# A change to a kernel

A Trainium2 kernel in raw Bass. Each change is traced through the code before it is run; then its result is given, and at the end why.

## The inputs

From the reference program:

~~~python
D_MODEL = 1024
BATCH = 1
SEQ = 512
DEPTH = 1
CONV_CH = D_MODEL
CONV_WIDTH = 31
HEAD_DIM = 64
N_Q_HEADS = D_MODEL // HEAD_DIM
N_KV_HEADS = N_Q_HEADS // 8
GROUP = N_Q_HEADS // N_KV_HEADS
WINDOW = 128
ROT_DIM = HEAD_DIM // 4
ROPE_THETA = 500000.0
W_CONV_COLS = 2 * CONV_CH
W_Q_COLS = N_Q_HEADS * HEAD_DIM
W_KV_COLS = N_KV_HEADS * HEAD_DIM
W_GATE_COLS = 2 * D_MODEL
IN_COLS = W_CONV_COLS + W_Q_COLS + 2 * W_KV_COLS + W_GATE_COLS
N_EXPERTS = 32
TOP_K = 4
D_EXPERT = D_MODEL
SWIGLU_LIMIT = 7.0
SWIGLU_ALPHA = 1.702
EXPERT_BLOCK = 128
RMS_EPS = 1e-5
LN_EPS = 1e-5
kernel_name = "hybrid_conformer_swa_sink_moe_block"
F32 = jnp.float32
_drawn_inputs = setup_inputs
def setup_inputs(seed: int = 0) -> dict:
    key = jax.random.key(seed)
    ks = jax.random.split(key, 20)
    L, D, C, E, F = DEPTH, D_MODEL, CONV_CH, N_EXPERTS, D_EXPERT
    nrm = lambda k, shape, fan: jax.random.normal(k, shape, F32) * (fan ** -0.5)
    x = jax.random.normal(ks[0], (BATCH, SEQ, D), F32)
    positions = jnp.broadcast_to(jnp.arange(SEQ, dtype=jnp.int32), (BATCH, SEQ))
    return {
        "x": x,
        "positions": positions,
        "g_mix_norm": 1.0 + 0.02 * jax.random.normal(ks[1], (L, D), F32),
        "w_in": nrm(ks[2], (L, D, IN_COLS), D),
        "w_dw": nrm(ks[3], (L, CONV_WIDTH, C), CONV_WIDTH),
        "b_dw": 0.01 * jax.random.normal(ks[4], (L, C), F32),
        "g_conv_ln": 1.0 + 0.02 * jax.random.normal(ks[5], (L, C), F32),
        "b_conv_ln": 0.01 * jax.random.normal(ks[6], (L, C), F32),
        "w_conv_out": nrm(ks[7], (L, C, D), C),
        "attn_sinks": 0.5 * jax.random.normal(ks[8], (L, N_Q_HEADS), F32),
        "w_attn_out": nrm(ks[9], (L, N_Q_HEADS * HEAD_DIM, D), N_Q_HEADS * HEAD_DIM),
        "w_out": nrm(ks[10], (L, D, D), D),
        "g_ffn_norm": 1.0 + 0.02 * jax.random.normal(ks[11], (L, D), F32),
        "w_router": nrm(ks[12], (L, D, E), D),
        "b_router": 0.01 * jax.random.normal(ks[13], (L, E), F32),
        "w_mlp1": nrm(ks[14], (L, E, D, 2 * F), D),
        "b_mlp1": 0.01 * jax.random.normal(ks[15], (L, E, 2 * F), F32),
        "w_mlp2": nrm(ks[16], (L, E, F, D), F),
        "b_mlp2": 0.01 * jax.random.normal(ks[17], (L, E, D), F32),
        "g_final": 1.0 + 0.02 * jax.random.normal(ks[18], (D,), F32),
    }
def setup_inputs(seed=0):
    import zlib
    import numpy as np
    out = dict(_drawn_inputs(seed))
    spreads = {}
    factors = {'b_conv_ln': 2.803, 'attn_sinks': 5.901, 'b_mlp1': 8.0, 'b_mlp2': 8.0, 'g_final': 2.906}
    for name, (base, spread) in spreads.items():
        noise = np.random.default_rng([zlib.crc32(name.encode()), seed]).standard_normal(out[name].shape)
        drawn = base * np.exp(spread * noise) if base else spread * noise
        out[name] = __import__('jax').numpy.asarray(drawn.astype(out[name].dtype))
    for name, factor in factors.items():
        out[name] = (out[name] * factor).astype(out[name].dtype)
    return out
~~~

## The kernel

This version passes the check below. Parts that the changes do not touch are left out, as marked.

~~~python
from contextlib import ExitStack
import numpy as np
import concourse.bass as bass
from concourse import mybir
F32 = mybir.dt.float32
BF16 = mybir.dt.bfloat16
I32 = mybir.dt.int32
ALU = mybir.AluOpType
ACT = mybir.ActivationFunctionType
AX = mybir.AxisListType
P = 128
D = 1024
SEQ = 512
TT = SEQ // P
KB = D // P
TAPS = 31
HALO = TAPS - 1
CW = SEQ + HALO
HEADS = 16
KV = 2
HD = 64
WIN = 128
SCALE = HD ** -0.5
EPS = 1e-5
E = 32
TOPK = 4
CAP = 96
G = 32
NG = CAP // G
FC = 256
LIMIT = 7.0
ALPHA = 1.702
MORE = (SEQ * TOPK) // CAP
NSLOT = 4
NU = 16
C_CONV, C_Q, C_KV, C_GATE, C_COUT, C_AOUT, C_WOUT, N_CHUNK = 0, 16, 24, 28, 44, 52, 60, 68
SKIP = 27
def used(n):
    return n + 1 if isinstance(n, int) and n < SKIP else n
def loads(n):
    return n // NSLOT + 1 - (n > SKIP and n % NSLOT == SKIP % NSLOT)
K_ID, K_MEAN, K_ONE, K_ROT, K_MASK = 0, 128, 256, 384, 512
K_FREQ = K_MASK + 512
K_HALFPI = K_FREQ + 1
K_PAD = K_HALFPI + 1
K_ROW = K_PAD + NG
K_P = K_ROW + NG
K_W = K_P + 1
B_TRI, B_ONE, B_SLOT = 0, 128, 256
HOT = NG * P + CAP
B_TOK = B_SLOT + HOT
B_W = B_TOK + TT * 3
V_DW, V_BDW, V_GLN, V_BLN, V_GMIX, V_BR = 0, 248, 256, 264, 272, 280
V_W = 281
TWO_PI = 2.0 * np.pi
PI_A = 6.28125
PI_B = float(np.floor((TWO_PI - PI_A) * 2**20) / 2**20)
PI_C = float(TWO_PI - PI_A - PI_B)
ROUND = 1.5 * 2.0**23
MASKED = -1e30
UNROUTED = 4096.0
class Tensors:
    pass
class Chain:
    def __init__(self, eng, sem):
        self.eng, self.sem, self.n = eng, sem, 0
    def add(self, ins):
        ins.then_inc(self.sem, 1)
        self.n += 1
    def sync(self, back=0, base=0):
        self.eng.wait_ge(self.sem, base + self.n - back)
    def link(self, ins, base=0):
        self.add(ins)
        self.sync(0, base)
def at(ap3, i):
    return ap3[:, bass.ds(i, 1), :].rearrange("p a n -> p (a n)")
def halves(ap, n):
    return ap.rearrange("p (a n) -> p a n", n=n)
def dense_half(nc, t):
    bank = t.bank
    ident = t.kf[:, K_ID:K_ID + P]
    eps = t.eps[:, 0:1]
    with nc.Block() as block:
        @block.sync
        def _(sp):
            sp.dma_start(t.kf[:, :], t.d_kf).then_inc(t.s_const, 16)
            for q in range(4):
                sp.dma_start(t.xT[:, 2 * q:2 * q + 2, :], t.d_xT[:, 2 * q:2 * q + 2, :]).then_inc(t.s_xT[q], 16)
            for s in range(NSLOT):
                sp.dma_start(t.wring[:, s, :], t.d_dense[s]).then_inc(t.s_w[s], 16)
            with sp.Fori(1, C_KV // NSLOT) as r:
                for s in range(NSLOT):
                    sp.wait_ge(t.s_prod, (r - 1) * NSLOT + s + 1)
                    sp.dma_start(t.wring[:, s, :], t.d_dense[bass.ds(r * NSLOT + s, 1)].rearrange("a p n -> (a p) n")).then_inc(t.s_w[s], 16)
            for n in range(C_KV, C_GATE + NSLOT):
                if n != SKIP:
                    if n - NSLOT != SKIP:
                        sp.wait_ge(t.s_prod, used(n - NSLOT))
                    sp.dma_start(t.wring[:, n % NSLOT, :], t.d_dense[n]).then_inc(t.s_w[n % NSLOT], 16)
            with sp.Fori(C_GATE // NSLOT + 1, N_CHUNK // NSLOT) as r:
                for s in range(NSLOT):
                    sp.wait_ge(t.s_prod, (r - 1) * NSLOT + s)
                    sp.dma_start(t.wring[:, s, :], t.d_dense[bass.ds(r * NSLOT + s, 1)].rearrange("a p n -> (a p) n")).then_inc(t.s_w[s], 16)
            sp.wait_ge(t.s_stat, 3)
            sp.wait_ge(t.s_ln, KB)
            sp.dma_start(t.h[:, :, :], t.d_x.rearrange("(a p) d -> p a d", p=P)).then_inc(t.s_x, 16)
            sp.wait_ge(t.s_merge, 2 * KB)
            for k in range(KB):
                sp.dma_start(t.w1[:, k, :], t.d_w1[0, k * P:(k + 1) * P, :]).then_inc(t.s_w1[k], 16)
            for j in range(4):
                sp.dma_start(t.w2[:, j, :, :], t.d_w2[0, j * FC:(j + 1) * FC, :].rearrange("(a p) n -> p a n", p=P)).then_inc(t.s_w2[j], 16)
            for j in range(TT):
                sp.wait_ge(t.s_u2, j + 1)
                sp.dma_start(t.d_u2[j * P:(j + 1) * P, :], t.u2[:, j, :]).then_inc(t.s_u2out, 16)
            sp.wait_ge(t.s_list, 1)
            sp.dma_start(t.d_list, t.listcol[:, :]).then_inc(t.s_listout, 16)
            sp.wait_ge(t.s_listout, 16)
            sp.dma_start(t.lists[:, :], t.d_list.rearrange("p c -> (p c)").unsqueeze(0)).then_inc(t.s_listin, 16)
            for j in range(TT):
                sp.wait_ge(t.s_acc, 2 * j + 2)
                sp.dma_start(t.d_acc[j * P:(j + 1) * P, :], t.h[:, j, :]).then_inc(t.s_accout, 16)
            sp.wait_ge(t.s_listin, 16)
            sp.wait_ge(t.s_u2out, 16 * TT)
            sp.wait_ge(t.s_accout, 16 * TT)
        @block.gpsimd
        def _(pool):
            pool.memset(t.cT[:, :, 0:HALO], 0.0).then_inc(t.s_zero, 1)
            pool.memset(t.kT[:, :, 0:WIN], 0.0).then_inc(t.s_zero, 1)
            pool.memset(t.v[:, 0, :], 0.0).then_inc(t.s_zero, 1)
            pool.wait_ge(t.s_rope, 2)
            pool.memset(t.zrow[:, :], 0.0).then_inc(t.s_zero, 1)
            pool.wait_ge(t.s_zero, 4)
            pool.dma_start(t.d_acc[SEQ:SEQ + P, :], t.zrow[:, :]).then_inc(t.s_scat, 48)
        @block.scalar
        def _(act):
# ... lines 136 to 150 left out
            with act.Fori(0, C_Q // NSLOT) as r:
                for s in range(2):
                    act.wait_ge(t.s_prod, r * 4 + s * 2 + 1)
                    act.activation(t.cT[:, bass.ds(r * 2 + s, 1), HALO:CW].rearrange("p a n -> p (a n)"), bank[2 * s][:, :], ACT.Copy).then_inc(t.s_evac, 1)
                    act.wait_ge(t.s_prod, r * 4 + s * 2 + 2)
                    act.activation(at(t.gates, r * 2 + s + KB), bank[2 * s + 1][:, :], ACT.Sigmoid).then_inc(t.s_evac, 1)
# ... lines 157 to 210 left out
        def _(pe):
            def product(out, s, rhs):
                for k in range(KB):
                    mm = pe.matmul(out, t.wring[:, s, k * P:(k + 1) * P], rhs[:, k, :], start=(k == 0), stop=(k == KB - 1))
                mm.then_inc(t.s_prod, 1)
# ... lines 216 to 240 left out
            for n in range(C_GATE, C_COUT):
                s = n % NSLOT
                pe.wait_ge(t.s_w[s], 16 * loads(n))
                pe.wait_ge(t.s_evac, n - 3 if n < C_GATE + 3 else n - NSLOT)
                product(bank[s][:, :], s, t.uT)
                i = n - C_GATE
# ... lines 247 to 359 left out
        def _(dve):
# ... lines 361 to 371 left out
            step.link(dve.tensor_scalar(t.ang[:, :], t.ang[:, :], 3.1415925, -3.1415925, ALU.min, ALU.max))
            dve.tensor_scalar(t.cos[:, :], t.ang[:, :], -1.0, None, ALU.mult).then_inc(t.s_ang, 1)
            dve.wait_ge(t.s_ang, 1)
            dve.tensor_tensor(t.cos[:, :], t.cos[:, :], t.ang[:, :], ALU.max).then_inc(t.s_ang, 1)
            dve.wait_ge(t.s_root, 1)
            step.link(dve.reciprocal(t.rstd[:, :], t.rstd[:, :]))
# ... lines 378 to 385 left out
                def tap(k):
                    return t.cT[:, bass.ds(i, 1), k:k + SEQ].rearrange("p a n -> p (a n)")
                def weight(k):
                    return t.chan[:, bass.ds(i * TAPS + V_DW + k, 1)]
# ... lines 390 to 412 left out
            for k in range(KB):
                dve.tensor_tensor(t.cv[:, k, :], t.cv[:, k, :], bank[6][:, :], ALU.subtract).then_inc(t.s_cent, 1)
            dve.wait_ge(t.s_cent, KB)
            dve.wait_ge(t.s_root, 2)
# ... lines 417 to 466 left out
            for j in range(TT):
                for c in range(2):
                    dve.tensor_tensor(t.h[:, j, c * SEQ:(c + 1) * SEQ], t.h[:, j, c * SEQ:(c + 1) * SEQ], bank[2 * j + c][:, :], ALU.add).then_inc(t.s_h, 1)
            dve.wait_ge(t.s_h, 2 * TT)
            dve.wait_ge(t.s_late, 32)
# ... lines 472 to 478 left out
            dve.wait_ge(t.s_route, 1)
            dve.tensor_scalar(t.lT[:, :], bank[4][:, 0:P], t.chan[:, V_BR:V_BR + 1], None, ALU.add).then_inc(t.s_lt, 1)
            dve.wait_ge(t.s_route, 2)
            step.link(dve.tensor_copy(t.logits[:, :, :], halves(bank[5][:, 0:P], E)))
            for j in range(TT):
                step.add(dve.max(t.top[:, j, :], t.logits[:, j, :]))
            step.sync()
            dve.tensor_scalar(t.nv1[:, :].unsqueeze(2), t.top[:, :, 0:1], -1.0, None, ALU.mult).then_inc(t.s_top, 1)
            v4 = t.top[:, :, TOPK - 1:TOPK].to_broadcast([P, TT, E])
            step.add(dve.tensor_tensor(t.sel[:, :, :], t.logits[:, :, :], v4, ALU.is_gt))
            step.link(dve.tensor_tensor(t.tie[:, :, :], t.logits[:, :, :], v4, ALU.is_equal))
            step.link(dve.tensor_reduce(t.room[:, :], t.sel[:, :, :], AX.X, ALU.add))
            step.link(dve.tensor_scalar(t.room[:, :], t.room[:, :], -1.0, float(TOPK), ALU.mult, ALU.add))
            for j in range(TT):
                step.add(dve.tensor_tensor_scan(t.rank[:, j, :], t.kf[:, K_ONE:K_ONE + E], t.tie[:, j, :], 0.0, ALU.mult, ALU.add))
# ... lines 494 to 499 left out
            step.link(dve.tensor_tensor(t.gate[:, :, :], t.gexp[:, :, :], t.sel[:, :, :], ALU.mult))
            step.link(dve.tensor_reduce(t.room[:, :], t.gate[:, :, :], AX.X, ALU.add))
            step.link(dve.reciprocal(t.room[:, :], t.room[:, :]))
            dve.tensor_tensor(t.gate[:, :, :], t.gate[:, :, :], t.room[:, :].unsqueeze(2).to_broadcast([P, TT, E]), ALU.mult).then_inc(t.s_gate, 1)
            dve.wait_ge(t.s_route, 4)
            step.link(dve.tensor_scalar(t.tie[:, :, :], t.sel[:, :, :], -UNROUTED, UNROUTED, ALU.mult, ALU.add))
            step.add(dve.tensor_tensor(t.place[:, :, :], halves(bank[6][:, 0:TT * E], E), t.tie[:, :, :], ALU.add))
            step.link(dve.tensor_copy(t.cnt[:, :], bank[7][:, 0:E]))
            step.link(dve.tensor_scalar(t.more[:, :], t.cnt[:, :], float(CAP), None, ALU.is_gt))
            for m in range(2, -(-SEQ // CAP)):
                step.link(dve.scalar_tensor_tensor(t.more[:, :], t.cnt[:, :], float(CAP * m), t.more[:, :], ALU.is_gt, ALU.add))
            step.link(dve.tensor_tensor_scan(t.run[:, :], t.kf[:, K_ONE:K_ONE + E], t.more[:, :], 0.0, ALU.mult, ALU.add))
            extra, own, before, isx = (t.tmp[:, c:c + 1] for c in range(4))
            pnum = t.kf[:, K_P:K_P + 1]
            step.link(dve.tensor_scalar(extra, pnum, float(E), None, ALU.subtract))
            step.add(dve.tensor_scalar(isx, pnum, float(E), None, ALU.is_ge))
            step.link(dve.tensor_scalar(t.below[:, :], t.run[:, :], extra, None, ALU.is_le))
            step.link(dve.tensor_reduce(own, t.below[:, :], AX.X, ALU.add))
            step.link(dve.tensor_tensor(t.below[:, :], t.below[:, :], t.more[:, :], ALU.mult))
            step.link(dve.tensor_reduce(before, t.below[:, :], AX.X, ALU.add))
            step.link(dve.tensor_scalar(own, own, float(E - 1), pnum, ALU.min, ALU.subtract))
            step.link(dve.tensor_tensor(own, own, isx, ALU.mult))
            step.add(dve.tensor_scalar(t.listcol[:, 0:1], own, pnum, None, ALU.add))
            step.link(dve.tensor_tensor(extra, extra, before, ALU.subtract))
            step.link(dve.tensor_scalar(extra, extra, 1.0, float(CAP), ALU.add, ALU.mult))
            step.link(dve.tensor_tensor(extra, extra, isx, ALU.mult))
            step.link(dve.tensor_scalar(t.listcol[:, 1:2], t.run[:, E - 1:E], float(E), None, ALU.add))
            dve.sem_inc(t.s_list, 1)
            dve.tensor_scalar(t.diag[:, :], ident, extra, None, ALU.mult).then_inc(t.s_diag, 1)
            for j in range(TT):
                step.add(dve.tensor_copy(t.bring[:, j, :, 0:3], t.kb[:, B_TOK + 3 * j:B_TOK + 3 * j + 3].unsqueeze(1).to_broadcast([P, E, 3])))
            dve.wait_ge(t.s_gate, 1)
            dve.wait_ge(t.s_route, 5)
            step.add(dve.tensor_copy(t.gT[:, :], bank[5][:, P:2 * P]))
            step.link(dve.tensor_copy(t.bring[:, :, :, 3], t.gate[:, :, :]))
            dve.sem_inc(t.s_gT, 1)
            step.link(dve.tensor_tensor(t.gate[:, :, :], t.gate[:, :, :], t.bring[:, :, :, 3], ALU.subtract))
            step.link(dve.tensor_copy(t.bring[:, :, :, 4], t.gate[:, :, :]))
            step.link(dve.tensor_tensor(t.gate[:, :, :], t.gate[:, :, :], t.bring[:, :, :, 4], ALU.subtract))
            step.link(dve.tensor_copy(t.bring[:, :, :, 5], t.gate[:, :, :]))
            for j in range(TT):
                for c in range(2):
                    dve.wait_ge(t.s_bias, 2 * j + c + 1)
                    dve.tensor_tensor(t.h[:, j, c * SEQ:(c + 1) * SEQ], t.h[:, j, c * SEQ:(c + 1) * SEQ], bank[2 * (j % 2) + c][:, :], ALU.add).then_inc(t.s_acc, 1)
            dve.wait_ge(t.s_first, 1)
            dve.tensor_copy(t.first[:, :], bank[4][:, 0:P]).then_inc(t.s_efirst, 1)
def mixture(nc, t):
    bank = t.bank
    ident = t.kf[:, K_ID:K_ID + P]
    PT, PX, PY = (5, 0, 1), (3, 4), (6, 7)
    with nc.Block() as block:
        def expert_of(eng, i):
            return eng.value_load(t.lists[0:1, bass.ds(i * 2, 1)], min_val=0, max_val=E - 1)
        def block_count(eng):
            return eng.value_load(t.lists[0:1, 1:2], min_val=E, max_val=E + MORE)
        @block.sync
        def _(sp):
            n = block_count(sp)
            with sp.Fori(0, n - 1) as i:
                e = expert_of(sp, i + 1)
                for k in range(KB):
                    sp.wait_ge(t.s_w1used, i * KB + k + 1)
                    sp.dma_start(t.w1[:, k, :], t.d_w1[bass.ds(e, 1), k * P:(k + 1) * P, :].rearrange("a p n -> (a p) n")).then_inc(t.s_w1[k], 16)
                for j in range(4):
                    sp.wait_ge(t.s_w2used, i * 4 + j + 1)
                    sp.dma_start(t.w2[:, j, :, :], t.d_w2[bass.ds(e, 1), j * FC:(j + 1) * FC, :].rearrange("e (a p) n -> p (e a) n", p=P)).then_inc(t.s_w2[j], 16)
        @block.gpsimd
        def _(pool):
            n = block_count(pool)
            def gather():
                pool.indirect_dma_start(out=t.xg[:, :], out_offset=None, in_=t.d_u2, in_offset=bass.IndirectOffsetOnAxis(ap=t.gidx[:, 0:1], axis=0)).then_inc(t.s_gather, 16)
            pool.wait_ge(t.s_gidx, 1)
            gather()
            with pool.Fori(0, n) as i:
                pool.wait_ge(t.s_gidx, i + 2)
                pool.wait_ge(t.s_xt, i * 2 + 2)
                pool.sem_inc(t.s_go, 1)
                gather()
                for g in range(NG):
                    pool.wait_ge(t.s_ysb, i * NG + g + 2)
                    pool.wait_ge(t.s_sidx, i + 1)
                    pool.sem_inc(t.s_go, 1)
                    pool.indirect_dma_start(out=t.d_acc4, out_offset=bass.IndirectOffsetOnAxis(ap=t.sidx[:, g:g + 1], axis=0), in_=t.ysb[:, g, :],
                                            in_offset=None, compute_op=ALU.add).then_inc(t.s_scat, 16)
            pool.wait_ge(t.s_gather, n * 16 + 16)
            pool.wait_ge(t.s_scat, n * 48 + 48)
        @block.scalar
        def _(act):
            n = block_count(act)
            def turn(i):
                act.wait_ge(t.s_xt, i * 2 + 1)
                act.activation(t.xe[:, 0:4, :], halves(bank[PX[0]][:, 0:4 * CAP], CAP), ACT.Copy).then_inc(t.s_xe, 1)
            act.dma_start(t.b1[:, :], t.d_b1[0]).then_inc(t.s_b1, 16)
            turn(0)
            with act.Fori(0, n) as i:
                for g in range(NG):
                    act.wait_ge(t.s_glu, i * NG + g + 1)
                    act.activation(t.sig[:, g, :], t.hb[:, g, 0:FC], ACT.Sigmoid, scale=ALPHA).then_inc(t.s_sig, 1)
                e = expert_of(act, i + 1)
                act.dma_start(t.b1[:, :], t.d_b1[bass.ds(e, 1)].rearrange("a p n -> (a p) n")).then_inc(t.s_b1, 16)
                turn(i + 1)
                act.wait_ge(t.s_scat, i * 48 + 48)
                for g in range(NG):
                    if g < NG - 1:
                        act.wait_ge(t.s_y, i * (NG - 1) + g + 1)
                    else:
                        act.wait_ge(t.s_w2used, i * 4 + 4)
                    act.activation(t.ysb[:, g, :], bank[PY[g % 2]][:, 0:FC], ACT.Copy, scale=t.sgate[:, bass.ds(i * NG + g, 1)]).then_inc(t.s_ysb, 1)
            act.wait_ge(t.s_b1, n * 16 + 16)
            act.sem_inc(t.s_go, 1)
        @block.tensor
        def _(pe):
            n = block_count(pe)
            def dispatch(i):
                e = expert_of(pe, i)
                pe.wait_ge(t.s_hot, i + 1)
                for g in range(NG):
                    for j in range(TT):
                        pe.matmul(bank[5][:, 8 * g:8 * g + 6], t.hot[:, j, g * P:(g + 1) * P], t.bring[:, j, bass.ds(e, 1), :].rearrange("p a n -> p (a n)"),
                                  start=(j == 0), stop=(j == TT - 1))
                for j in range(TT):
                    mm = pe.matmul(bank[5][0:CAP, 32:35], t.hot[:, j, NG * P:], t.bring[:, j, bass.ds(e, 1), 0:3].rearrange("p a n -> p (a n)"),
                                   start=(j == 0), stop=(j == TT - 1), tile_position=(0, 0))
                mm.then_inc(t.s_disp, 1)
            def turn(i):
                pe.wait_ge(t.s_gather, i * 16 + 16)
                for c in range(2):
                    for x in range(4):
                        k = 4 * c + x
                        mm = pe.transpose(bank[PX[c]][:, x * CAP:(x + 1) * CAP], t.xg[:, k * P:(k + 1) * P], ident[0:CAP, 0:CAP])
                    mm.then_inc(t.s_xt, 1)
            def up(k, g):
                for c in range(4):
                    cols = t.w1[:, k, :].rearrange("p (a n) -> p a n", a=2)[:, :, c * FC:(c + 1) * FC]
                    mm = pe.matmul(halves(bank[g][c * G:(c + 1) * G, :], FC), t.xe[:, k, g * G:(g + 1) * G], cols,
                                   start=(k == 0), stop=(k == KB - 1), tile_position=(0, c * G))
                return mm
            def turn_act(i, g):
                pe.wait_ge(t.s_a, i * NG + g + 1)
                for x in range(2):
                    mm = pe.transpose(bank[PT[g]][:, x * P:(x + 1) * P], t.a[:, g, x * P:(x + 1) * P], ident)
                mm.then_inc(t.s_at, 1)
            def down(i, g):
                pe.wait_ge(t.s_ae, i * NG + g + 1)
                pe.wait_ge(t.s_ysb, i * NG + (2 if g == 2 else 1))
                for b in range(4):
                    if g == 0:
                        pe.wait_ge(t.s_w2[b], i * 16 + 16)
                    for x in range(2):
                        for c in range(4):
                            mm = pe.matmul(bank[PY[g % 2]][c * G:(c + 1) * G, 0:FC], t.aT[:, g, x, b * G:(b + 1) * G], t.w2[:, b, x, c * FC:(c + 1) * FC],
                                           start=(b == 0 and x == 0), stop=(b == 3 and x == 1), tile_position=(0, c * G))
                    if g == NG - 1:
                        mm.then_inc(t.s_w2used, 1)
                if g < NG - 1:
                    mm.then_inc(t.s_y, 1)
            dispatch(0)
            turn(0)
            with pe.Fori(0, n) as i:
                pe.wait_ge(t.s_xe, i * 2 + 2)
                pe.wait_ge(t.s_hfree, i * NG + NG)
                for k in range(4):
                    pe.wait_ge(t.s_w1[k], i * 16 + 16)
                    for g in range(NG):
                        mm = up(k, g)
                    mm.then_inc(t.s_w1used, 1)
                    if k == 0:
                        pe.wait_ge(t.s_slots, i + 1)
                        dispatch(i + 1)
                for g in range(NG):
                    for k in range(4, KB):
                        if g == 0:
                            pe.wait_ge(t.s_w1[k], i * 16 + 16)
                        mm = up(k, g)
                        if g == NG - 1:
                            mm.then_inc(t.s_w1used, 1)
                    if g < NG - 1:
                        mm.then_inc(t.s_up, 1)
                pe.wait_ge(t.s_slots, i + 2)
                turn_act(i, 0)
                turn(i + 1)
                turn_act(i, 1)
                down(i, 0)
                turn_act(i, 2)
                down(i, 1)
                down(i, 2)
        @block.vector
        def _(dve):
            n = block_count(dve)
            dve.sem_inc(t.s_hfree, NG)
            dve.sem_inc(t.s_ysb, 1)
            def find(i, chain, base):
                e = expert_of(dve, i)
                for j in range(TT):
                    ins = dve.tensor_scalar(t.hot[:, j, :], t.kb[:, B_SLOT:B_SLOT + HOT], t.first[:, bass.ds(i, 1)],
                                            t.place[:, j, bass.ds(e, 1)], ALU.add, ALU.is_equal)
                    if j < TT - 1:
                        chain.add(ins)
                chain.sync(0, base)
                ins.then_inc(t.s_hot, 1)
            def slots(i, chain, base):
                dve.wait_ge(t.s_disp, i + 1)
                chain.add(dve.tensor_copy(t.slot[:, :, :], bank[5][:, 0:24].rearrange("p (a n) -> p a n", n=8)[:, :, 0:6]))
                dve.tensor_copy(t.rowf[:, 0:2], bank[5][0:CAP, 32:34]).then_inc(t.s_slots, 1)
                chain.sync(0, base)
                dve.wait_ge(t.s_slots, i + 2)
                q, r, one = (t.slot[:, :, c] for c in range(3))
                chain.add(dve.tensor_tensor(t.rowf[:, 2:3], t.rowf[:, 0:1], t.rowf[:, 1:2], ALU.add))
                chain.add(dve.tensor_tensor(q, q, r, ALU.add))
                chain.link(dve.tensor_tensor(one, one, t.kf[:, K_PAD:K_PAD + NG], ALU.mult), base)
                dve.tensor_scalar(t.gidx[:, :], t.rowf[:, 2:3], 0.25, None, ALU.mult).then_inc(t.s_gidx, 1)
                chain.add(dve.tensor_tensor(q, q, t.kf[:, K_ROW:K_ROW + NG], ALU.add))
                chain.link(dve.tensor_tensor(t.slot[:, :, 3], t.slot[:, :, 3], t.slot[:, :, 4], ALU.add), base)
                chain.link(dve.tensor_tensor(t.srow[:, bass.ds(i * NG, NG)], q, one, ALU.add), base)
                chain.link(dve.tensor_tensor(t.sgate[:, bass.ds(i * NG, NG)], t.slot[:, :, 3], t.slot[:, :, 5], ALU.add), base)
            def turn(i):
                dve.wait_ge(t.s_xt, i * 2 + 2)
                dve.tensor_copy(t.xe[:, 4:8, :], halves(bank[PX[1]][:, 0:4 * CAP], CAP)).then_inc(t.s_xe, 1)
            def gated(i, g, chain, base):
                if g < NG - 1:
                    dve.wait_ge(t.s_up, i * (NG - 1) + g + 1)
                else:
                    dve.wait_ge(t.s_w1used, i * KB + KB)
                if g == 0:
                    dve.wait_ge(t.s_b1, i * 16 + 16)
                dve.tensor_tensor(t.hb[:, g, :], bank[g][:, :], t.b1[:, :], ALU.add).then_inc(t.s_hfree, 1)
                dve.wait_ge(t.s_hfree, i * NG + g + 1 + NG)
                dve.tensor_scalar(t.hb[:, g, 0:FC], t.hb[:, g, 0:FC], LIMIT, None, ALU.min).then_inc(t.s_glu, 1)
                chain.link(dve.tensor_scalar(t.hb[:, g, FC:], t.hb[:, g, FC:], LIMIT, -LIMIT, ALU.min, ALU.max), base)
                dve.wait_ge(t.s_glu, i * NG + g + 1)
                chain.link(dve.scalar_tensor_tensor(t.a[:, g, :], t.hb[:, g, FC:], 1.0, t.hb[:, g, 0:FC], ALU.add, ALU.mult), base)
            def swiglu(i, g):
                dve.wait_ge(t.s_sig, i * NG + g + 1)
                dve.tensor_tensor(t.a[:, g, :], t.a[:, g, :], t.sig[:, g, :], ALU.mult).then_inc(t.s_a, 1)
            def turned(i, g):
                dve.wait_ge(t.s_at, i * NG + g + 1)
                dve.tensor_copy(t.aT[:, g, :, :], halves(bank[PT[g]][:, 0:2 * P], P)).then_inc(t.s_ae, 1)
            pre = Chain(dve, t.s_pre)
            dve.sem_inc(t.s_slots, 1)
            find(0, pre, 0)
            slots(0, pre, 0)
            turn(0)
            STEPS = 3 + 8 + 2 * NG
            with dve.Fori(0, n) as i:
# ... lines 744 to 746 left out
                dve.wait_ge(t.s_scat, i * 48 + 48)
                dve.tensor_copy(t.sidx[:, :], t.srow[:, bass.ds(i * NG, NG)]).then_inc(t.s_sidx, 1)
                for g in range(2):
                    gated(i, g, step, base)
# ... lines 751 to 761 left out
        def _(sp):
            sp.dma_start(t.gfin[:, :], t.d_gfin.partition_broadcast(P)).then_inc(t.s_fin, 16)
            for j in range(TT):
                sp.dma_start(t.h[:, j, :], t.d_acc[j * P:(j + 1) * P, :]).then_inc(t.s_hin[j], 16)
            for j in range(TT):
                sp.wait_ge(t.s_res, j + 1)
                sp.dma_start(t.out[j * P:(j + 1) * P, :], t.u2[:, j, :]).then_inc(t.s_out, 16)
            sp.wait_ge(t.s_out, 16 * TT)
        @block.scalar
        def _(act):
            for j in range(TT):
                act.wait_ge(t.s_hin[j], 16)
                act.activation(t.u2[:, j, :], t.h[:, j, :], ACT.Square, accum_out=t.ss[:, j:j + 1]).then_inc(t.s_fss, 1)
                act.wait_ge(t.s_fss, j + 1)
                act.activation(t.ss[:, j:j + 1], t.ss[:, j:j + 1], ACT.Sqrt, bias=t.eps[:, 0:1], scale=1.0 / D).then_inc(t.s_froot, 1)
        @block.vector
        def _(dve):
            dve.wait_ge(t.s_fin, 16)
            for j in range(TT):
                dve.wait_ge(t.s_froot, j + 1)
                dve.reciprocal(t.ss[:, j:j + 1], t.ss[:, j:j + 1]).then_inc(t.s_frec, 1)
                dve.wait_ge(t.s_frec, j + 1)
                dve.scalar_tensor_tensor(t.u2[:, j, :], t.h[:, j, :], t.ss[:, j:j + 1], t.gfin[:, :], ALU.mult, ALU.mult).then_inc(t.s_res, 1)
def build(nc, io):
    with ExitStack() as ctx:
# ... lines 787 to 794 left out
        t.d_sinks = io["d_sinks"]
        t.d_wr = io["d_wr"]
        t.d_gffn = io["d_gffn"]
        t.d_gfin = io["d_gfin"]
        t.d_b2 = io["d_b2"]
        t.d_b1 = io["d_b1"]
        t.d_w1 = io["d_w1"]
        t.d_w2 = io["d_w2"]
        t.out = io["out"]
        def sb(name, shape, dt=F32):
            return ctx.enter_context(nc.sbuf_tensor(name, shape, dt))
        def sem(name):
            return ctx.enter_context(nc.semaphore(name))
        def sems(name, n):
            return [sem(f"{name}_{i}") for i in range(n)]
        t.d_acc = nc.dram_tensor("acc", (SEQ + P, D), F32, kind="Internal").ap()
        t.d_acc4 = t.d_acc.rearrange("r (c n) -> (r c) n", n=FC)
        t.d_u2 = nc.dram_tensor("u2_rows", (SEQ, D), F32, kind="Internal").ap()
        t.d_list = nc.dram_tensor("block_list", (P, 2), I32, kind="Internal").ap()
        big = sb("big", [P, 24576])
        t.w1 = big[:, 0:16384].rearrange("p (k n) -> p k n", k=KB)
        t.w2 = big[:, 16384:24576].rearrange("p (j a n) -> p j a n", j=4, a=2)
        t.qT = halves(big[:, 0:4096], SEQ)
        t.gates = halves(big[:, 4096:12288], SEQ)
        t.cT = halves(big[:, 12288:12288 + KB * CW], CW)
        t.cv = halves(big[:, 16640:20736], SEQ)
        t.kT = halves(big[:, 20736:22016], SEQ + WIN)
        t.v = halves(big[:, 22016:22656], P)
        xT = sb("xT", [P, 4096])
        t.xT = t.oT = halves(xT[:, :], SEQ)
        t.u2 = halves(xT[:, :], D)
        uT = sb("uT", [P, 4096])
        t.uT = halves(uT[:, :], SEQ)
        t.h = halves(uT[:, :], D)
        ring = sb("ring", [P, 4096])
        t.wring = halves(ring[:, :], D)
        t.xg = ring[0:CAP, 0:1024]
# ... lines 832 to 834 left out
        t.gfin = ring[:, 0:1024]
        mix = sb("mix", [P, 4096])
        t.mix = t.u2T = halves(mix[:, :], SEQ)
        t.a = halves(mix[:, 0:768], FC)
        t.aT = mix[:, 768:1536].rearrange("p (g x n) -> p g x n", g=NG, x=2)
        t.ysb = halves(mix[:, 1536:2304], FC)
        t.hot = halves(mix[:, 2304:2304 + TT * HOT // 2].bitcast(BF16), HOT)
        sm = sb("sm", [P, 2048])
        t.sm = sm[:, :].rearrange("p (u x n) -> p u x n", u=2, x=4)
        t.gffn, t.b2, t.kb32 = sm[:, 0:1024], sm[:, 1024:2048], sm[:, 0:B_W]
        t.pT = sb("pT", [P, 2, 4, P])
        rope = sb("rope", [P, 1024])
        t.sin, t.cos, t.junk = rope[:, 0:512], rope[:, 512:1024], rope[:, :]
        angles = sb("angles", [P, 1024])
        t.ang, t.pos_i, t.zrow = angles[:, 0:512], angles[:, 512:1024].bitcast(I32), angles[:, :]
        t.rstd, t.odd, t.b1 = (sb(x, [P, 512]) for x in ("rstd", "odd", "b1"))
        t.kf, t.kb, t.chan = sb("kf", [P, K_W]), sb("kb", [P, B_W], BF16), sb("chan", [P, V_W])
        t.sinks, t.wr, t.eps = sb("sinks_sb", [P, HEADS]), sb("wr", [P, KB * E]), sb("eps", [P, 1])
        t.negm, t.rsum, t.esink, t.mx = (sb(x, [P, NU, 4]) for x in ("negm", "rsum", "esink", "mx"))
        t.ss, t.nv1, t.room = (sb(x, [P, TT]) for x in ("ss", "nv1", "room"))
        t.lT, t.gT, t.diag, t.first = (sb(x, [P, P]) for x in ("lT", "gT", "diag", "first"))
        t.logits, t.sel, t.tie, t.rank, t.gexp, t.gate, t.place = (
            sb(x, [P, TT, E]) for x in ("logits", "sel", "tie", "rank", "gexp", "gate", "place"))
        t.selb, t.top = sb("selb", [P, TT, E], BF16), sb("top", [P, TT, 8])
        t.cnt, t.more, t.run, t.below = (sb(x, [P, E]) for x in ("cnt", "more", "run", "below"))
        t.tmp, t.listcol, t.lists = sb("tmp", [P, 4]), sb("listcol", [P, 2], I32), sb("lists", [1, 2 * P], I32)
        t.bring = sb("bring", [P, TT, E, 6], BF16)
        t.slot, t.rowf, t.gidx, t.sidx = sb("slot", [P, NG, 6]), sb("rowf", [CAP, 3]), sb("gidx", [CAP, 1], I32), sb("sidx", [P, NG], I32)
        t.srow, t.sgate = sb("srow", [P, NG * 64]), sb("sgate", [P, NG * 64])
        t.bank = [ctx.enter_context(nc.psum_tensor(f"bank{i}", [P, 512], F32)) for i in range(8)]
        t.s_const = sem("s_const")
        t.s_sq = sem("s_sq")
        t.s_stat = sem("s_stat")
        t.s_eps = sem("s_eps")
        t.s_root = sem("s_root")
        t.s_ang = sem("s_ang")
        t.s_rope = sem("s_rope")
        t.s_prod = sem("s_prod")
        t.s_evac = sem("s_evac")
        t.s_gated = sem("s_gated")
        t.s_cent = sem("s_cent")
        t.s_lnt = sem("s_lnt")
        t.s_lns = sem("s_lns")
        t.s_ln = sem("s_ln")
# ... lines 879 to 922 left out
        t.s_w1used = sem("s_w1used")
        t.s_w2used = sem("s_w2used")
# ... lines 925 to 932 left out
        t.s_sig = sem("s_sig")
        t.s_y = sem("s_y")
        t.s_hot = sem("s_hot")
        t.s_disp = sem("s_disp")
        t.s_a = sem("s_a")
        t.s_at = sem("s_at")
        t.s_ae = sem("s_ae")
        t.s_hfree = sem("s_hfree")
        t.s_up = sem("s_up")
        t.s_slots = sem("s_slots")
        t.s_pre = sem("s_pre")
        t.s_step = sem("s_step")
# ... lines 945 to 952 left out
        t.s_w = sems("s_w", NSLOT)
        t.s_w1 = sems("s_w1", KB)
        t.s_w2 = sems("s_w2", 4)
        t.s_hin = sems("s_hin", TT)
# ... lines 957 to 959 left out
def constants():
    p = np.arange(P)
    kf = np.zeros((P, K_W), np.float32)
    kf[:, K_ID:K_ID + P] = np.eye(P)
    kf[:, K_MEAN:K_MEAN + P] = 1.0 / D
    kf[:, K_ONE:K_ONE + P] = 1.0
    rot = HD // 8
    for head in range(2):
        for d in range(rot):
            kf[head * HD + d + rot, K_ROT + head * HD + d] = -1.0
            kf[head * HD + d, K_ROT + head * HD + d + rot] = 1.0
            freq = np.float32(500000.0) ** np.float32(-2.0 * d / (2 * rot))
            kf[head * HD + d, K_FREQ] = kf[head * HD + d + rot, K_FREQ] = freq
    q, k = np.arange(WIN)[:, None] + WIN, np.arange(2 * WIN)[None, :]
    band = (q - k >= 0) & (q - k < WIN)
    kf[:, K_MASK:K_MASK + 256] = np.where(band, 0.0, MASKED)
    kf[:, K_MASK + 256:K_MASK + 512] = np.where(band & (k >= WIN), 0.0, MASKED)
    kf[:, K_HALFPI] = np.pi / 2
    tile, token = p // G, p % G
    for g in range(NG):
        pad = 4 * (SEQ + g * G + token)
        kf[:, K_PAD + g] = -pad
        kf[:, K_ROW + g] = pad + tile
    kf[:, K_P] = p
    kb = np.zeros((P, B_W), np.float32)
    kb[:, B_TRI:B_TRI + P] = p[:, None] < p[None, :]
    kb[:, B_ONE:B_ONE + P] = 1.0
    for g in range(NG):
        kb[:, B_SLOT + g * P:B_SLOT + (g + 1) * P] = g * G + token[None, :]
    kb[:, B_SLOT + NG * P:B_SLOT + HOT] = np.arange(CAP)
    for j in range(TT):
        kb[:, B_TOK + 3 * j:B_TOK + 3 * j + 3] = np.stack([np.full(P, 4 * P * j), 4 * p, np.ones(P)], 1)
    return kf, kb
def lay_out(a):
    def blocks(w):
        n = w.shape[1] // P
        return w.reshape(KB, P, n, P).transpose(2, 1, 0, 3).reshape(n, P, KB * P)
    def by_channel(v):
        return v.reshape(KB, P).T
    w_in = a["w_in"][0]
    conv_value, conv_gate, wq, wk, wv, gates = np.split(w_in, np.cumsum([D, D, D, KV * HD, KV * HD]), axis=1)
    pairs = np.stack([blocks(conv_value), blocks(conv_gate)], 1).reshape(16, P, D)
    twice = np.concatenate([wk[:, 0:HD], wk[:, 0:HD], wk[:, HD:], wk[:, HD:]], 1)
    dense = np.concatenate([
        pairs, blocks(wq), blocks(twice), blocks(wv), np.zeros((1, P, D), np.float32), blocks(gates),
        blocks(a["w_conv_out"][0]), blocks(a["w_attn_out"][0]), a["w_out"][0].reshape(KB, P, D)])
    kf, kb = constants()
    w_dw = a["w_dw"][0].reshape(TAPS, KB, P).transpose(2, 1, 0).reshape(P, KB * TAPS)
    router_bias = np.tile(a["b_router"][0], TT).reshape(P, 1)
    chan = np.concatenate([w_dw] + [by_channel(a[x][0]) for x in ("b_dw", "g_conv_ln", "b_conv_ln", "g_mix_norm")] + [router_bias], 1)
    sinks = a["attn_sinks"][0].reshape(4, 2, 2).transpose(0, 2, 1).reshape(HEADS)
    b1 = a["b_mlp1"][0].reshape(E, 2, 4, FC).transpose(0, 2, 1, 3).reshape(E, 4, 1, 2 * FC)
    return {
        "d_kf": kf, "d_kb": kb, "d_dense": dense, "d_chan": chan,
        "d_x": a["x"][0], "d_xT": a["x"][0].T.reshape(KB, P, SEQ).transpose(1, 0, 2),
        "d_pos": a["positions"].astype(np.int32).reshape(SEQ), "d_sinks": sinks,
        "d_wr": a["w_router"][0].reshape(KB, P, E).transpose(1, 0, 2).reshape(P, KB * E),
        "d_gffn": a["g_ffn_norm"][0], "d_gfin": a["g_final"],
        "d_b2": np.tile(a["b_mlp2"][0], (TT, 1)), "d_b1": np.broadcast_to(b1, (E, 4, G, 2 * FC)).reshape(E, P, 2 * FC),
        "d_w1": a["w_mlp1"][0], "d_w2": a["w_mlp2"][0],
    }
def kernel(**inputs):
    import concourse.bacc as bacc
    from concourse.bass_utils import run_bass_kernel_spmd as run
    arrays = {k: np.ascontiguousarray(v) for k, v in lay_out({k: np.asarray(v) for k, v in inputs.items()}).items()}
    nc = bacc.Bacc("TRN2", target_bir_lowering=False, num_devices=1)
    io = {name: nc.dram_tensor(f"in_{name}", x.shape, mybir.dt.from_np(x.dtype), kind="ExternalInput").ap() for name, x in arrays.items()}
    io["out"] = nc.dram_tensor("out_rows", (SEQ, D), F32, kind="ExternalOutput").ap()
    build(nc, io)
    r = run(nc, [{f"in_{k}": v for k, v in arrays.items()}], core_ids=[0])
    return r.results[0]["out_rows"].reshape(1, SEQ, D)
~~~

## The check

Each version is built for the chip and then run in the instruction-level simulator with its race detector on. The run must end, and the outputs must be finite and agree with the reference within bounds. A version can fail by a data race, a semaphore race, a deadlock, NaN or inf, wrong values, a read of memory that it has not written, or a refusal by the build. The simulator fills memory that was never written with NaN and refuses most reads of bytes that still belong to an earlier tile. The race detector takes semaphore waits and drains, with what follows from them, as order. Queue order serves between TensorE's matmuls and transposes, except in the row-tile case below; on another engine it does not order a compute instruction's write after an earlier compute instruction's read, whatever the distance. It also counts as data races, when nothing orders them, two engines on one PSUM bank and 32-partition quadrant, reads included; two matmuls from different row tiles of one tiling mode into one bank and quadrant; and two Pool instructions in which different Q7 cores both read or both write the same 16 partitions, the cores being counted from each operand's start partition. A wait on an engine's compute instruction covers its earlier compute instructions. Most reads of SBUF or PSUM bytes last written under another tensor's name are refused, padding included.

## Change 1, to the kernel above

~~~diff
--- before.py
+++ after.py
@@ -32,6 +32,7 @@
 ALPHA = 1.702
 MORE = (SEQ * TOPK) // CAP
 NSLOT = 4
+LIST = 3
 NU = 16
 C_CONV, C_Q, C_KV, C_GATE, C_COUT, C_AOUT, C_WOUT, N_CHUNK = 0, 16, 24, 28, 44, 52, 60, 68
 SKIP = 27
@@ -45,7 +46,8 @@
 K_PAD = K_HALFPI + 1
 K_ROW = K_PAD + NG
 K_P = K_ROW + NG
-K_W = K_P + 1
+K_E = K_P + 1
+K_W = K_E + E
 B_TRI, B_ONE, B_SLOT = 0, 128, 256
 HOT = NG * P + CAP
 B_TOK = B_SLOT + HOT
@@ -523,7 +525,13 @@
             step.link(dve.tensor_tensor(extra, extra, before, ALU.subtract))
             step.link(dve.tensor_scalar(extra, extra, 1.0, float(CAP), ALU.add, ALU.mult))
             step.link(dve.tensor_tensor(extra, extra, isx, ALU.mult))
-            step.link(dve.tensor_scalar(t.listcol[:, 1:2], t.run[:, E - 1:E], float(E), None, ALU.add))
+            step.add(dve.tensor_scalar(t.listcol[:, 1:2], t.run[:, E - 1:E], float(E), None, ALU.add))
+            step.link(dve.tensor_scalar(own, own, pnum, None, ALU.add))
+            step.link(dve.tensor_scalar(t.below[:, :], t.kf[:, K_E:K_E + E], own, None, ALU.is_equal))
+            step.link(dve.tensor_tensor(t.below[:, :], t.below[:, :], t.cnt[:, :], ALU.mult))
+            step.link(dve.tensor_reduce(own, t.below[:, :], AX.X, ALU.add))
+            step.link(dve.tensor_tensor(own, own, extra, ALU.subtract))
+            step.link(dve.tensor_scalar(t.listcol[:, 2:3], own, 0.0, None, ALU.max))
             dve.sem_inc(t.s_list, 1)
             dve.tensor_scalar(t.diag[:, :], ident, extra, None, ALU.mult).then_inc(t.s_diag, 1)
             for j in range(TT):
@@ -549,7 +557,7 @@
     PT, PX, PY = (5, 0, 1), (3, 4), (6, 7)
     with nc.Block() as block:
         def expert_of(eng, i):
-            return eng.value_load(t.lists[0:1, bass.ds(i * 2, 1)], min_val=0, max_val=E - 1)
+            return eng.value_load(t.lists[0:1, bass.ds(i * LIST, 1)], min_val=0, max_val=E - 1)
         def block_count(eng):
             return eng.value_load(t.lists[0:1, 1:2], min_val=E, max_val=E + MORE)
         @block.sync
@@ -639,8 +647,8 @@
                 for x in range(2):
                     mm = pe.transpose(bank[PT[g]][:, x * P:(x + 1) * P], t.a[:, g, x * P:(x + 1) * P], ident)
                 mm.then_inc(t.s_at, 1)
-            def down(i, g):
-                pe.wait_ge(t.s_ae, i * NG + g + 1)
+            def down(i, g, last):
+                pe.wait_ge(t.s_ae, i * NG + g + 2)
                 pe.wait_ge(t.s_ysb, i * NG + (2 if g == 2 else 1))
                 for b in range(4):
                     if g == 0:
@@ -649,45 +657,65 @@
                         for c in range(4):
                             mm = pe.matmul(bank[PY[g % 2]][c * G:(c + 1) * G, 0:FC], t.aT[:, g, x, b * G:(b + 1) * G], t.w2[:, b, x, c * FC:(c + 1) * FC],
                                            start=(b == 0 and x == 0), stop=(b == 3 and x == 1), tile_position=(0, c * G))
-                    if g == NG - 1:
+                    if g == last:
                         mm.then_inc(t.s_w2used, 1)
-                if g < NG - 1:
+                if g < last:
                     mm.then_inc(t.s_y, 1)
+            def work(i, groups):
+                last = groups - 1
+                for k in range(4):
+                    pe.wait_ge(t.s_w1[k], i * 16 + 16)
+                    for g in range(groups):
+                        mm = up(k, g)
+                    mm.then_inc(t.s_w1used, 1)
+                    if k == 0:
+                        pe.wait_ge(t.s_slots, i + 1)
+                        dispatch(i + 1)
+                for g in range(groups):
+                    for k in range(4, KB):
+                        if g == 0:
+                            pe.wait_ge(t.s_w1[k], i * 16 + 16)
+                        mm = up(k, g)
+                        if g == last:
+                            mm.then_inc(t.s_w1used, 1)
+                    if g < last:
+                        mm.then_inc(t.s_up, 1)
+                if groups < NG:
+                    pe.wait_ge(t.s_w1used, i * KB + KB)
+                    pe.sem_inc(t.s_up, 1)
+                pe.wait_ge(t.s_slots, i + 2)
+                turn_act(i, 0)
+                turn(i + 1)
+                turn_act(i, 1)
+                down(i, 0, last)
+                if groups == NG:
+                    turn_act(i, 2)
+                else:
+                    pe.wait_ge(t.s_ae, i * NG + 3)
+                    pe.sem_inc(t.s_at, 1)
+                down(i, 1, last)
+                if groups == NG:
+                    down(i, 2, last)
+                else:
+                    pe.wait_ge(t.s_w2used, i * 4 + 4)
+                    pe.sem_inc(t.s_y, 1)
             dispatch(0)
             turn(0)
             with pe.Fori(0, n) as i:
                 pe.wait_ge(t.s_xe, i * 2 + 2)
                 pe.wait_ge(t.s_hfree, i * NG + NG)
-                for k in range(4):
-                    pe.wait_ge(t.s_w1[k], i * 16 + 16)
-                    for g in range(NG):
-                        mm = up(k, g)
-                    mm.then_inc(t.s_w1used, 1)
-                    if k == 0:
-                        pe.wait_ge(t.s_slots, i + 1)
-                        dispatch(i + 1)
-                for g in range(NG):
-                    for k in range(4, KB):
-                        if g == 0:
-                            pe.wait_ge(t.s_w1[k], i * 16 + 16)
-                        mm = up(k, g)
-                        if g == NG - 1:
-                            mm.then_inc(t.s_w1used, 1)
-                    if g < NG - 1:
-                        mm.then_inc(t.s_up, 1)
-                pe.wait_ge(t.s_slots, i + 2)
-                turn_act(i, 0)
-                turn(i + 1)
-                turn_act(i, 1)
-                down(i, 0)
-                turn_act(i, 2)
-                down(i, 1)
-                down(i, 2)
+                pe.wait_ge(t.s_ae, i * NG + 1)
+                tokens = pe.value_load(t.lists[0:1, bass.ds(i * LIST + 2, 1)], min_val=0, max_val=SEQ)
+                with pe.If(tokens > (NG - 1) * G):
+                    work(i, NG)
+                with pe.Else():
+                    work(i, NG - 1)
         @block.vector
         def _(dve):
             n = block_count(dve)
             dve.sem_inc(t.s_hfree, NG)
             dve.sem_inc(t.s_ysb, 1)
+            dve.sem_inc(t.s_ae, 1)
             def find(i, chain, base):
                 e = expert_of(dve, i)
                 for j in range(TT):
@@ -810,7 +838,7 @@
         t.d_acc = nc.dram_tensor("acc", (SEQ + P, D), F32, kind="Internal").ap()
         t.d_acc4 = t.d_acc.rearrange("r (c n) -> (r c) n", n=FC)
         t.d_u2 = nc.dram_tensor("u2_rows", (SEQ, D), F32, kind="Internal").ap()
-        t.d_list = nc.dram_tensor("block_list", (P, 2), I32, kind="Internal").ap()
+        t.d_list = nc.dram_tensor("block_list", (P, LIST), I32, kind="Internal").ap()
         big = sb("big", [P, 24576])
         t.w1 = big[:, 0:16384].rearrange("p (k n) -> p k n", k=KB)
         t.w2 = big[:, 16384:24576].rearrange("p (j a n) -> p j a n", j=4, a=2)
@@ -857,7 +885,7 @@
             sb(x, [P, TT, E]) for x in ("logits", "sel", "tie", "rank", "gexp", "gate", "place"))
         t.selb, t.top = sb("selb", [P, TT, E], BF16), sb("top", [P, TT, 8])
         t.cnt, t.more, t.run, t.below = (sb(x, [P, E]) for x in ("cnt", "more", "run", "below"))
-        t.tmp, t.listcol, t.lists = sb("tmp", [P, 4]), sb("listcol", [P, 2], I32), sb("lists", [1, 2 * P], I32)
+        t.tmp, t.listcol, t.lists = sb("tmp", [P, 4]), sb("listcol", [P, LIST], I32), sb("lists", [1, LIST * P], I32)
         t.bring = sb("bring", [P, TT, E, 6], BF16)
         t.slot, t.rowf, t.gidx, t.sidx = sb("slot", [P, NG, 6]), sb("rowf", [CAP, 3]), sb("gidx", [CAP, 1], I32), sb("sidx", [P, NG], I32)
         t.srow, t.sgate = sb("srow", [P, NG * 64]), sb("sgate", [P, NG * 64])
@@ -981,6 +1009,7 @@
         kf[:, K_PAD + g] = -pad
         kf[:, K_ROW + g] = pad + tile
     kf[:, K_P] = p
+    kf[:, K_E:K_E + E] = np.arange(E)
     kb = np.zeros((P, B_W), np.float32)
     kb[:, B_TRI:B_TRI + P] = p[:, None] < p[None, :]
     kb[:, B_ONE:B_ONE + P] = 1.0
~~~

### Trace

1. The hunks in diff order:
   - `LIST = 3`, and `K_E`/`K_W` (`kf` grows by 32 columns).
   - DVE router tail: `own` and `below` are recomputed and `listcol[:, 2:3]` is written.
   - `expert_of` uses stride `LIST`.
   - `down` gains `last` and its `s_ae` target moves from +1 to +2.
   - PE loop body becomes `work(i, groups)` under `pe.If`/`pe.Else`, with self-waits and `pe.sem_inc` on `s_up`, `s_at`, `s_y`. A `s_ae` wait and a `value_load` join the loop head.
   - DVE adds `dve.sem_inc(t.s_ae, 1)`.
   - `d_list`, `listcol`, `lists` are widened.
   - `constants()` fills `K_E`.

2. Space. In bytes per partition:
   - `big` 98304, four 16 KiB buffers 65536, `sm` 8192, `pT`+`rope`+`angles` 12288, three of 2048: total 190464.
   - `kf` is 1033+32 = 1065 words, 4260. `kb` 1496, `chan` 1124, `sinks`/`wr`/`eps` 1092, NU tiles 1024: 199460.
   - `ss`/`nv1`/`room` 48, four of 512, seven of 512, `selb`/`top` 384, the four `cnt` tiles 512: 206036.
   - `tmp` 16, `listcol` 12, `lists` 1536, `bring` 1536, `slot` to `sidx` 100, `srow`/`sgate` 1536: 210772.

   The Trainium skill's SBUF page gives about 208 KiB usable, 212992. About 2.2 KB remain; rounding a dozen small tensors to 32 bytes costs about 300. It fits on the printed allocations.

3. Initialisation and indices. `kf` arrives whole by one DMA from `constants()`, so `K_E` holds 0..31 before use. `listcol` columns 0, 1 and 2 are all written before `sem_inc(t.s_list)`, the last through `step.link`. `lists` flattens `p c` with c = 3, so row i has expert at 3i, tokens at 3i+2, and n at index 1, as `block_count` reads. The largest row read is n ≤ 32+21 = 53, index 161 of 384.

4. Values in column 2. `own` was (expert − p)·isx; the new line adds p, giving the expert. `below` becomes a one-hot over `K_E`, is multiplied by `cnt` and reduced to that expert's count. `extra` is 0 for a first block and CAP·(index+1) for an overflow block, the same offset the `diag` scaling uses. With cnt 60: tokens 60. With cnt 150: first block 150, overflow block 150−96 = 54. The final max with 0 guards unused rows. Each in-place write follows a `link`; the one `add` (column 1) writes bytes the next instruction does not touch. `extra` itself is only read, so `diag` still sees it.

5. Threshold. `tokens > 64` takes three groups. At exactly 64, ranks run 0..63 (`B_TRI` is strict), filling groups 0 and 1. Could a real token sit in group 2 on the short path? No: slots 64..95 have no match there.

6. What do the other engines do with group 2 on the short path? `gated(i,2)` reads bank 2, `turned(i,2)` reads bank 1, ACT evacuates bank 6 with `sgate` of group 2. Even in trip 0, bank 2 was fully written in the dense half (`bank[2 * (j % 2) + c]`, j odd, read over 512 columns), so it is finite. Bank 1 holds this trip's `up` and bank 6 this trip's `down(0)`. The `hot` matmul gives zero gate, so `ysb` is finite·0 = 0, scattered to pad rows since `one` is 0 and `K_ROW` is a pad address. PE reads neither `a[:,2]` nor `aT[:,2]`. No NaN source appears.

7. Counts on the short path, trip i:
   - `s_w1used`: 4 in the first loop, 4 at g = last = 1; 8.
   - `s_up`: one at g = 0, one `sem_inc`; 2, matching `i * (NG - 1) + g + 1`.
   - `s_at`: two transposes and one `sem_inc`; 3.
   - `s_y`: `down(0)` plus `sem_inc`; 2.
   - `s_w2used`: four from `down(1)`; 4.

   On the long path they are 8, 2, 3, 2, 4 as before. Mixed trips keep the sums.

8. Could a bare `sem_inc` fire before the matmul it stands for? The PSUM page warns that a sequencer increment waits only for dispatch. `s_up` is preceded by `pe.wait_ge(t.s_w1used, i * KB + KB)`, the completion of `up(7,1)`; `s_y` by `s_w2used >= i*4+4`, the completion of `down(1)`. The third `s_at` carries no transpose result, and its wait `i * NG + 3` follows `turned(i,1)`, hence both transposes' increments. Each value has one possible source.

9. Offset of `s_ae`. The initial 1 makes value i·3+g+2 mean `turned(i,g)` is done, and `down` uses exactly that. Trip 0: the head waits for 1, `down(0)` for 2, the short path for 3, `down(1)` for 3, `down(2)` for 4. The head wait also orders the initial increment before the first `tensor_copy` increment.

10. Removed wait. The old `down(i,2)` implied `turned(i,2)` had finished reading bank 1 before the next trip's `up(0,1)` wrote it. On the short path nothing in `work` says so. The head's `pe.wait_ge(t.s_ae, i * NG + 1)` at trip i+1 asks for 3i+4, which is `turned(i,2)`. Bank 2 is covered by `s_hfree` 3i+6, after `gated(i,2)`. Bank 6's late ACT read is covered by `down(i+1,0)` waiting `s_ysb` 3i+4. `turned(i,1)`'s read of bank 0 precedes `turned(i,2)`. Nothing is left uncovered.

11. Overwrites in SBUF. `w1[k]` is reloaded after `s_w1used`, raised by the last group's matmul, which follows the others in order; `w2` likewise through `down(last)`. `aT[:,g]` is rewritten after the next trip's transpose, behind all `down`s on PE. `xe` is rewritten after `turn(i+1)`, behind all `up`s.

12. Deadlock. PE's new block on `s_ae` 3i+3 needs `turned(i,1)`, which needs `s_at` 3i+2, already raised. `turned(i,2)` then gets 3i+3. The DVE order in lines 751–761 is left out; the long path likewise has `down(0)` before `turn_act(2)`, and the wait in `turned(1)` itself needs nothing from group 2. The head wait at i+1 needs only `turned(i,2)`, whose `swiglu` hangs on ACT's `sig`, independent of PE.

13. Legality. `value_load` on PE from `lists` is already used by `expert_of`; whether `pe.If`/`pe.Else` take this form and how registers fare across branches the Trainium skill does not say. `dispatch` loads its expert inside each branch, so nothing crosses between them. The new DVE operands are fp32 SBUF with `[P,1]` scalars.

14. Weighing. No fault was found. The riskiest new access is `turned(i,2)` reading bank 1 on the short path against the next trip's `up`; `pe.wait_ge(t.s_ae, i * NG + 1)` closes it. The remaining doubt is the builder's handling of the branch and the unseen DVE lines. The forecast is a pass.

Verdict before the run: it passes the check (chance of passing: 82 in 100).

### Result

The version passed the check.

## Why change 1 passed

A near version failed with a data race:

~~~text
PsumBankConflict: PSUM bank conflict (core 0): DVE READ(bank5) and the earlier PE WRITE(bank5) both use PSUM bank 5, partitions 0-31, and nothing orders them: the earlier instruction is PE instruction #1264 and engine DVE is only synchronized with PE instructions through #1262.
Prior Instruction I-3966 :  PE Matmult out=[dt.float32@bank5_set+128:[[512, 128], [1, 128]]] in=[dt.float32@kf_set:[[1065, 128], [1, 128]], dt.float32@mix_set+128:[[4096, 128], [1, 128]]] start_tensor_calc=True stop_tensor_calc=True is_transpose=True tile_size=(128, 128) tile_position=(0, 0)  update:S[s_at]++1
[cut]
~~~

From that version to this one:

~~~diff
--- before.py
+++ after.py
@@ -684,5 +684,4 @@
                     pe.wait_ge(t.s_w1used, i * KB + KB)
                     pe.sem_inc(t.s_up, 1)
-                    pe.sem_inc(t.s_at, 1)
                 pe.wait_ge(t.s_slots, i + 2)
                 turn_act(i, 0)
@@ -692,4 +691,7 @@
                 if groups == NG:
                     turn_act(i, 2)
+                else:
+                    pe.wait_ge(t.s_ae, i * NG + 3)
+                    pe.sem_inc(t.s_at, 1)
                 down(i, 1, last)
                 if groups == NG:
~~~

The third `s_at` increment on the two-group path has no transpose behind it, so its place decides what DVE's waits mean. `turned(i, g)` waits for `s_at` at `i * NG + g + 1`. Here the bare `pe.sem_inc(t.s_at, 1)` follows `pe.wait_ge(t.s_ae, i * NG + 3)`. With the initial 1 on `s_ae`, that value needs `turned(i, 1)` finished. Both earlier values of `s_at` were therefore used, and can only have come from completed transposes.

The near version had the bare increment before `turn_act(i, 0)`. `s_at` reached 3i+1 with no transpose of group 0 done, so the wait of `turned(i, 0)` was met early. The message fits: the PE write goes to `bank5_set+128` from `mix_set+128`, which is `x` = 1 of group 0 in `bank[PT[0]]`, and DVE is synchronized only through #1262, before #1264. The DVE reader is not named; likely it is the `tensor_copy` in `turned(i, 0)`.

The deciding rule comes from code and message: a wait on a count orders only the increments that it needs to be met, with what follows from them. The other handover, `turned(i, 2)` reading bank 1, is covered by the head wait `i * NG + 1`, which at the next trip is 3i+4.

On a chip. No chip run of this version is shown, and a pass in the simulator leaves that open.

The trace in hindsight. The forecast was right. Steps 7 and 8 decided the case: three `s_at` increments per trip, the third only after `turned(i,1)`. Step 10's 3i+4, 3i+6 and `s_ysb` 3i+4 recount correctly, as does step 2's 210772.

Step 3 is false in "index 161 of 384": row 53 is read only by `expert_of` at 3·53 = 159, and `tokens` stops at row 52, index 158. Step 12 is false in "independent of PE": `sig` follows `s_glu`, and `gated(i,2)` waits for `s_w1used` at `i * KB + KB`, raised by PE, though earlier in the trip, so no cycle forms. Step 13 is false in "The new DVE operands are fp32 SBUF": `listcol`, whose column 2 the last new instruction writes, is I32.

Step 12 rested partly on left-out DVE lines, and step 2's rounding is a guess. The pass settles the space, the branch form and the absence of deadlock.

To carry over. When a branch skips work but keeps its semaphore counts with a bare increment, check that the work behind every lower count on that semaphore is known complete before it, not only that the total per trip agrees.
